# A change to a kernel

A Trainium2 kernel in raw Bass. Each change is traced through the code before it is run; then its result is given, and at the end why.

## The inputs

From the reference program:

~~~python
D_MODEL = 1024
BATCH = 1
SEQ = 512
DEPTH = 2
GRID_W = 64
CTX_LEN = 256
NORM_EPS = 1e-6
HEAD_DIM = D_MODEL // 16
GLA_HEADS = 4
GLA_DV = HEAD_DIM
GLA_DK = HEAD_DIM // 2
GLA_GATE_RANK = 16
GLA_TAU = 16.0
GLA_CHUNK = 64
NAT_HEADS = 4
NAT_DH = HEAD_DIM
NAT_WIN_R = 8
NAT_WIN_C = 16
DIFF_HEADS = 4
DIFF_DH = HEAD_DIM
Q_BLOCK = 128
ROPE_BASE = 10000.0
PEER_HEADS = 8
PEER_NKEYS = 128
PEER_EXPERTS = PEER_NKEYS * PEER_NKEYS
PEER_QDIM = 128
PEER_HALF = PEER_QDIM // 2
PEER_TOPK = 16
PEER_TOKEN_BLOCK = 128
GLA_WIDTH = GLA_HEADS * GLA_DV
NAT_WIDTH = NAT_HEADS * NAT_DH
DIFF_WIDTH = DIFF_HEADS * 2 * DIFF_DH
MIX_WIDTH = GLA_WIDTH + NAT_WIDTH + DIFF_WIDTH
PROJ_SIZES = (GLA_HEADS * GLA_DK, GLA_HEADS * GLA_DK, GLA_WIDTH, GLA_WIDTH, GLA_GATE_RANK, GLA_GATE_RANK,
              NAT_WIDTH, NAT_WIDTH, NAT_WIDTH, DIFF_WIDTH, DIFF_WIDTH, DIFF_WIDTH)
PROJ_WIDTH = sum(PROJ_SIZES)
kernel_name = "hybrid_gla_natten_diffattn_peer_dit"
def setup_inputs(seed: int = 0) -> dict:
    key = jax.random.key(seed)
    ks = jax.random.split(key, 21)
    D = D_MODEL
    def nrm(k, shape, s):
        return jax.random.normal(k, shape, jnp.float32) * s
    return {
        "x": nrm(ks[0], (BATCH, SEQ, D), 1.0),
        "c": nrm(ks[1], (BATCH, D), 1.0),
        "ctx": nrm(ks[2], (BATCH, CTX_LEN, D), 1.0),
        "c_ctx": nrm(ks[3], (D,), 1.0),
        "ada_w": nrm(ks[4], (DEPTH, D, 6 * D), 0.5 * D ** -0.5),
        "ada_b": nrm(ks[5], (DEPTH, 6 * D), 0.01),
        "norm1_g": 1.0 + nrm(ks[6], (DEPTH, D), 0.02),
        "norm2_g": 1.0 + nrm(ks[7], (DEPTH, D), 0.02),
        "w_in": nrm(ks[8], (DEPTH, D, PROJ_WIDTH), D ** -0.5),
        "gla_gate_up": nrm(ks[9], (DEPTH, 2, GLA_GATE_RANK, GLA_HEADS * GLA_DK), GLA_GATE_RANK ** -0.5),
        "gla_gate_b": 1.0 + nrm(ks[10], (DEPTH, 2, GLA_HEADS * GLA_DK), 0.1),
        "gla_norm_g": 1.0 + nrm(ks[11], (DEPTH, GLA_WIDTH), 0.02),
        "nat_rpb": nrm(ks[12], (DEPTH, NAT_HEADS, 2 * NAT_WIN_R - 1, 2 * NAT_WIN_C - 1), 0.1),
        "diff_lambda": nrm(ks[13], (DEPTH, 4, DIFF_DH), 0.1),
        "diff_norm_g": 1.0 + nrm(ks[14], (DEPTH, DIFF_WIDTH), 0.02),
        "w_out": nrm(ks[15], (DEPTH, MIX_WIDTH, D), MIX_WIDTH ** -0.5),
        "peer_wq": nrm(ks[16], (DEPTH, D, PEER_HEADS * PEER_QDIM), D ** -0.5),
        "peer_subkeys": nrm(ks[17], (DEPTH, 2, PEER_NKEYS, PEER_HALF), PEER_HALF ** -0.5),
        "peer_u": nrm(ks[18], (DEPTH, PEER_EXPERTS, D), D ** -0.5),
        "peer_v": nrm(ks[19], (DEPTH, PEER_EXPERTS, D), PEER_HEADS ** -0.5),
        "final_g": 1.0 + nrm(ks[20], (D,), 0.02),
    }
def setup_inputs(seed=0):
    import zlib
    import numpy as np
    out = dict(_drawn_inputs(seed))
    spreads = {}
    factors = {'ada_b': 3.184,
     'norm1_g': 5.821,
     'norm2_g': 15.387,
     'gla_gate_b': 5.074,
     'gla_norm_g': 8.0,
     'nat_rpb': 8.0,
     'diff_lambda': 5.866,
     'diff_norm_g': 37.867,
     'final_g': 8.747}
    for name, (base, spread) in spreads.items():
        noise = np.random.default_rng([zlib.crc32(name.encode()), seed]).standard_normal(out[name].shape)
        drawn = base * np.exp(spread * noise) if base else spread * noise
        out[name] = jnp.asarray(drawn.astype(out[name].dtype))
    for name, factor in factors.items():
        out[name] = (out[name] * factor).astype(out[name].dtype)
    return out
~~~

## The kernel

This version passes the check below. Parts that the changes do not touch are left out, as marked.

~~~python
from contextlib import ExitStack
from math import exp as _exp
import numpy as np
import concourse.bass as bass
from concourse import mybir
ALU = mybir.AluOpType
ACT = mybir.ActivationFunctionType
F32 = mybir.dt.float32
U8 = mybir.dt.uint8
U32 = mybir.dt.uint32
AX_X = mybir.AxisListType.X
P = 128
D = 1024
# ... lines 14 to 17 left out
NT = CT + LT
# ... lines 19 to 25 left out
HEADS = 4
# ... lines 27 to 29 left out
NLEV = len(LEVELS) + 1
# ... lines 31 to 39 left out
def shape_constants():
# ... lines 41 to 43 left out
    for a, pos in enumerate((t // GRID_W, t % GRID_W)):
# ... lines 45 to 49 left out
    levels = np.zeros((P, 2, NLEV, P), np.float32)
    for n, s in enumerate(LEVELS):
        same = j // (2 * s) == i // (2 * s)
        levels[:, 0, n] = same & (j // s % 2 == 0) & (i // s % 2 == 1)
        levels[:, 1, n] = same & (j // s % 2 == 1) & (i // s % 2 == 0)
    levels[:, :, NLEV - 1] = (i == j)[:, None]
# ... lines 56 to 60 left out
    return {
        "rope": rope.reshape(SEQ, 128), "levels": levels.reshape(P, 2 * NLEV * P),
# ... lines 63 to 188 left out
def norm_modulate(nc, m, l, gain, which, t0, HT, st, block, ht, rows_of, H=None, after=None, squares=True):
# ... lines 190 to 196 left out
    ev0, ev1 = ht
    tiles = list(range(t0, NT))
    n = len(tiles)
# ... lines 200 to 208 left out
    def _(act):
        for i, t in enumerate(tiles if squares else []):
# ... lines 211 to 215 left out
        for i, t in enumerate(tiles):
            act.wait_ge(trs, i + 1)
            nc.scalar.activation(HT[:, 0:4, t * P:(t + 1) * P], tr[:, i % 2, 0].rearrange("p (k n) -> p k n", n=P),
                                 ACT.Copy).then_inc(ev0, 1)
    @block.vector
    def _(dve):
# ... lines 222 to 236 left out
        def evacuate(i):
            t = tiles[i]
            dve.wait_ge(trs, i + 1)
            nc.vector.tensor_copy(HT[:, 4:8, t * P:(t + 1) * P],
                                  tr[:, i % 2, 1].rearrange("p (k n) -> p k n", n=P)).then_inc(ev1, 1)
        for i, t in enumerate(tiles):
# ... lines 243 to 246 left out
            if i:
                evacuate(i - 1)
        evacuate(n - 1)
    @block.gpsimd
    def _(pool):
        pool.wait_ge(shifts, 16 * len(streams))
        for i, t in enumerate(tiles):
# ... lines 254 to 257 left out
    def _(pe):
        for i, t in enumerate(tiles):
            pe.wait_ge(hb, i + 1)
            if i >= 2:
                pe.wait_ge(ev0, i - 1)
# ... lines 263 to 269 left out
def project(nc, m, l, HT, PR, scratch):
# ... lines 271 to 275 left out
    with Stage(nc, f"proj{l}") as st:
# ... lines 277 to 286 left out
        work = [(c, t) for c, (_, _, need) in enumerate(PROJ_CHUNKS) for t in range(NT) if need or not last or t >= CT]
        with nc.Block() as block:
# ... lines 289 to 307 left out
            def _(sp):
                for c, (c0, wd, _) in enumerate(PROJ_CHUNKS):
# ... lines 310 to 327 left out
            def _(act):
                if not first:
                    return
                for p, part in enumerate(PARTS):
# ... lines 332 to 337 left out
                for p, part in enumerate(PARTS):
# ... lines 339 to 342 left out
            def _(dve):
                for i, (c, t) in enumerate(work):
# ... lines 345 to 360 left out
def build(nc, a, out, stop=None, keep=None):
# ... lines 362 to 365 left out
    m.c_small, m.c_rope, m.c_levels = a["small"], a["rope"], a["levels"]
# ... lines 367 to 391 left out
def layer(nc, m, l, stop):
    t0 = CT if l == DEPTH - 1 else 0
    with nc.sbuf_tensor(f"Y{l}", [P, NT, D], F32) as Y:
        with nc.sbuf_tensor(f"PR{l}", [P, NT, PROJ], F32) as PR:
            with nc.sbuf_tensor(f"HT{l}", [P, KD, TOK], F32) as HT:
                project(nc, m, l, HT, PR, Y)
                if stop == "proj":
                    return
            gla(nc, m, l, PR, Y)
            if stop == "gla":
                return
            neighbourhood(nc, m, l, PR, Y)
            if stop == "nat":
                return
            differential(nc, m, l, PR, Y)
            if stop == "diff":
                return
        experts(nc, m, l, t0, Y)
# ... lines 410 to 416 left out
def gla(nc, m, l, PR, Y):
# ... lines 418 to 420 left out
    with ExitStack() as ctx:
# ... lines 422 to 428 left out
        gla_scores(nc, m, l, t0, PR, Y, QT, KT, B, QW, S, orders)
def gla_gates(nc, m, l, PR, QT, KT, B, QW, S, orders):
    with Stage(nc, f"gates{l}") as st:
# ... lines 432 to 446 left out
        with nc.Block() as block:
# ... lines 448 to 452 left out
            def _(pe):
# ... lines 454 to 478 left out
                for i, (d, n) in enumerate(steps):
# ... lines 480 to 488 left out
            def _(act):
                for t in range(NT):
                    act.wait_ge(trs, t + 1)
                    act.wait_ge(evg, t + 1)
                    nc.scalar.activation(KT[:, t * P:(t + 1) * P], tr[:, t % 2, P:2 * P], ACT.Copy).then_inc(evk, 1)
# ... lines 494 to 500 left out
                    nc.scalar.activation(e[:, d], e[:, d], ACT.Ln, bias=1.0).then_inc(lns, 1)
                    n += 2
                for d in range(2):
                    act.wait_ge(args, d + 1)
                    first, second = B[:, d, :, 1 - d:P + 1 - d], a[:, d].rearrange("p (t s) -> p t s", s=P)
                    e3, g3 = (x[:, d].rearrange("p (t s) -> p t s", s=P) for x in (e, g))
                    nc.scalar.activation(e3, first, ACT.Exp, scale=1.0 / TAU).then_inc(expw, 1)
                    nc.scalar.activation(g3, second, ACT.Exp, scale=1.0 / TAU).then_inc(expw, 1)
                    nc.scalar.activation(tot[:, d], B[:, d, :, P], ACT.Exp, scale=1.0 / TAU).then_inc(expd, 1)
                for i, (d, n) in enumerate(steps):
                    act.wait_ge(ktr, i + 1)
                    nc.scalar.activation(KN[:, d, orders[d][n]], tr[:, i % 2, 0:P], ACT.Copy).then_inc(kn, 1)
            @block.vector
            def _(dve):
                link = Chain(dve, chain)
                nc.vector.memset(ones[:], 1.0)
                nc.vector.memset(B[:, :, :, 0:1], 0.0)
                link(nc.vector.memset(S[:, :, 0], 0.0))
                dve.wait_ge(btr, 1)
                nc.vector.tensor_copy(bcol[:], acc[:, 0, 0:2]).then_inc(bready, 1)
                for t in range(NT):
                    dve.wait_ge(trs, t + 1)
                    nc.vector.tensor_scalar(QT[:, t * P:(t + 1) * P], tr[:, t % 2, 0:P], 32 ** -0.5, None, ALU.mult).then_inc(evq, 1)
                    nc.vector.tensor_copy(GT[:, :, t * P:(t + 1) * P], tr[0:16, t % 2, 2 * P:4 * P].rearrange(
                        "p (d n) -> p d n", d=2)).then_inc(evg, 1)
                dve.wait_ge(bready, 1)
                for d in range(2):
                    dve.wait_ge(zs, d + 1)
                    nc.vector.tensor_scalar(g[:, d], Z[:, d, 0:TOK], bcol[:, d:d + 1], None, ALU.add).then_inc(zbs, 1)
                for d in range(2):
                    dve.wait_ge(lns, d + 1)
                    link(nc.vector.scalar_tensor_tensor(out=g[:, d], in0=g[:, d], scalar=0.0, in1=e[:, d],
                                                        op0=ALU.min, op1=ALU.subtract))
                    for t in range(NT):
                        ins = nc.vector.tensor_tensor_scan(B[:, d, t, 1:P + 1], ones[:], g[:, d, t * P:(t + 1) * P], 0.0,
                                                           ALU.mult, ALU.add)
                    link(ins)
                    nc.vector.tensor_tensor(a[:, d].rearrange("p (t s) -> p t s", s=P),
                                            stretch(B[:, d, :, P:P + 1], P), B[:, d, :, 1 - d:P + 1 - d],
                                            ALU.subtract).then_inc(args, 1)
                dve.wait_ge(evq, NT)
                dve.wait_ge(evk, NT)
                for d in range(2):
                    entry, exit_ = (e, g) if d == 0 else (g, e)
                    dve.wait_ge(expw, 2 * d + 2)
                    nc.vector.tensor_tensor(KW[:, d], KT[:], exit_[:, d], ALU.mult).then_inc(kw, 1)
                    nc.vector.tensor_tensor(QW[:, d], QT[:], entry[:, d], ALU.mult)
                dve.wait_ge(expd, 2)
                for i, (d, n) in enumerate(steps):
                    t = orders[d][n]
                    dve.wait_ge(upd, i + 1)
                    nc.vector.tensor_tensor(U[:, d], acc[:, i % 2, 0:256], m.block, ALU.mult).then_inc(us, 1)
                    dve.wait_ge(us, i + 1)
                    link(nc.vector.scalar_tensor_tensor(out=S[:, d, n + 1], in0=S[:, d, n], scalar=tot[:, d, t:t + 1],
                                                        in1=U[:, d], op0=ALU.mult, op1=ALU.add))
def level_half(ap, s, half):
    return ap.rearrange("p (n a s) -> p n a s", a=2, s=s)[:, :, half]
def gla_scores(nc, m, l, t0, PR, Y, QT, KT, B, QW, S, orders):
# ... lines 559 to 565 stand in the diff
        QF = st.sb("QF", [P, NLEV - 1, P])
        Q = st.sb("Q", [P, 2, NLEV, HEADS, P])
        A = st.sb("A", [P, 2, HEADS, P])
        levels = A[:].rearrange("p b h i -> p (b h) i")
        sc = st.ps("sc", [P, BANKS, 512])
        O = st.ps("O", [P, 2, 512])
        loaded = st.sem("loaded")
        masked, zeroed, subs, absd, decays, khat, qf, qexp, scs, cps, outs, ev0, ev1, chain = (st.sem(x) for x in (
            "masks", "zeroed", "subs", "absd", "decays", "khat", "qf", "qexp", "scores", "copies", "outs", "ev0", "ev1", "chain"))
        head_rows = [slice(32 * h, 32 * h + 32) for h in range(HEADS)]
        with nc.Block() as block:
            @block.sync
            def _(sp):
                for d in range(2):
                    if d:
                        sp.wait_ge(masked, d)
                    sp.dma_start(levels, m.c_levels.rearrange("p (d n i) -> p d n i", d=2, n=NLEV)[:, d]).then_inc(loaded, 16)
            @block.scalar
            def _(act):
                def decay(n):
                    F = K[:, n % 3]
                    act.wait_ge(subs, (n + 1) * len(LEVELS))
                    nc.scalar.activation(F, F, ACT.Abs).then_inc(absd, 1)
                    act.wait_ge(absd, n + 1)
# ... lines 590 to 597 stand in the diff
                        nc.scalar.activation(Q[rows, n % 2, NLEV - 1, h], QT[rows, t * P:(t + 1) * P], ACT.Copy)
                    act.wait_ge(qf, n + 1)
                    for h, rows in enumerate(head_rows):
                        ins = nc.scalar.activation(Q[rows, n % 2, 0:NLEV - 1, h], QF[rows], ACT.Copy)
# ... lines 602 to 624 stand in the diff
            @block.tensor
            def _(pe):
                def output(n):
                    d, t = tiles[n]
                    pe.wait_ge(cps, NLEV * (n + 1))
                    if n >= 2:
                        pe.wait_ge(*((ev0, n - 1) if n - 2 < n_dir else (ev1, n - 1 - n_dir)))
                    nc.tensor.matmul(O[:, n % 2, 0:256], QW[:, d, t * P:(t + 1) * P], S[:, d, orders[d].index(t)],
                                     start=True, stop=False, skip_group_check=True)
                    for h in range(HEADS):
                        mm = nc.tensor.matmul(O[:, n % 2, 64 * h:64 * h + 64], A[:, n % 2, h], PR[:, t, GV + 64 * h:GV + 64 * h + 64],
                                              start=False, stop=h == HEADS - 1, skip_group_check=True)
                    mm.then_inc(outs, 1)
                for n, (d, t) in enumerate(tiles):
                    pe.wait_ge(khat, n + 1)
                    pe.wait_ge(qexp, n + 1)
                    for lv in range(NLEV):
                        k = n * NLEV + lv
                        if k >= BANKS:
                            pe.wait_ge(cps, k - BANKS + 1)
                        q = Q[:, n % 2, lv].rearrange("p h i -> p (h i)")
                        if lv < NLEV - 1:
                            nc.tensor.matmul(sc[:, k % BANKS, 0:256], K[:, n % 3, lv], level_half(q, LEVELS[lv], 1 - d),
                                             start=True, stop=True).then_inc(scs, 1)
                        else:
                            nc.tensor.matmul(sc[:, k % BANKS], KT[:, t * P:(t + 1) * P], q, start=True, stop=True).then_inc(scs, 1)
                    if n:
                        output(n - 1)
                output(len(tiles) - 1)
            @block.vector
            def _(dve):
                link = Chain(dve, chain)
                def difference(n, lv):
                    d, t = tiles[n]
                    s = LEVELS[lv]
                    if n >= 3 and lv == 0:
                        dve.wait_ge(scs, NLEV * (n - 2))
                    b = B[:, d, t, 1 - d:P + 1 - d].rearrange("p (n s) -> p n s", s=2 * s)
                    border = b[:, :, s - 1:s] if d == 0 else b[:, :, s:s + 1]
                    nc.vector.tensor_tensor(K[:, n % 3, lv].rearrange("p (n s) -> p n s", s=2 * s),
                                            b, stretch(border, 2 * s), ALU.subtract).then_inc(subs, 1)
                def operands(n):
                    t = tiles[n][1]
                    dve.wait_ge(decays, n + 1)
                    if n:
                        dve.wait_ge(qexp, n)
                    nc.vector.tensor_tensor(QF[:], K[:, n % 3], bcast(QT[:, t * P:(t + 1) * P], 1, NLEV - 1),
                                            ALU.mult).then_inc(qf, 1)
                def evacuate(n):
                    d, t = tiles[n]
                    if d == 1:
                        dve.wait_ge(outs, n + 1)
                        if n == n_dir:
                            dve.wait_ge(ev0, n_dir)
                        nc.vector.tensor_tensor(Y[:, t, 0:256], Y[:, t, 0:256], O[:, n % 2, 0:256], ALU.add).then_inc(ev1, 1)
                for n in range(2):
# ... lines 681 to 686 stand in the diff
                        dve.wait_ge(outs, n - 1)
                    if n % n_dir < 2:
                        link(nc.vector.memset(A[:, n % 2], 0.0))
                    for lv in range(NLEV):
                        k = n * NLEV + lv
                        dve.wait_ge(scs, k + 1)
                        into = A[:, n % 2].rearrange("p h i -> p (h i)")
                        if lv < NLEV - 1:
                            s = LEVELS[lv]
                            into = level_half(into, s, 1 - d).rearrange("p (h n) s -> p h n s", h=HEADS)
                            mask = bcast(level_half(masks[:, d, lv], s, 1 - d), 1, HEADS)
                            src = sc[:, k % BANKS, 0:256].rearrange("p (h n s) -> p h n s", h=HEADS, s=s)
                        else:
                            into = A[:, n % 2]
                            mask = bcast(masks[:, d, lv], 1, HEADS)
                            src = sc[:, k % BANKS].rearrange("p (h i) -> p h i", h=HEADS)
                        if lv:
                            dve.wait_ge(cps, k)
                        nc.vector.copy_predicated(into, mask, src).then_inc(cps, 1)
                        if lv < NLEV - 1 and n + 2 < len(tiles):
# ... lines 707 to 714 stand in the diff
def differential(nc, m, l, PR, Y):
    attention(nc, m, l, PR, Y, "diff")
def attention(nc, m, l, PR, Y, kind):
    diff = kind == "diff"
    maps = 2 if diff else 1
    last = l == DEPTH - 1
    CQ = 4 if diff else 2
    q0, k0, v0 = (DQ, DK, DV) if diff else (NQ, NK, NV)
    dv = 128 if diff else 64
    y0 = 512 if diff else 256
    tq = CT if last else 0
    units = [(t, h) for t in range(tq, NT) for h in range(HEADS)]
    keys = [TOK if t >= CT else CTX for t, _ in units]
    wide = [int(n == TOK) for n in keys]
    N = len(units)
    first_wide = wide.index(1)
    with Stage(nc, f"{kind}{l}") as st:
        QT, KT = st.sb("QT", [P, CQ, 2, TOK]), st.sb("KT", [P, CQ, TOK])
        E = st.sb("E", [P, 2, maps, TOK])
        AT = st.sb("AT", [P, 2, TOK])
        stat = st.sb("stat", [P, 3, 16])
        S = st.ps("S", [P, 2, 1024])
        tr = st.ps("tr", [P, 2, 512])
        O = st.ps("O", [P, 2, 512])
        names = ("prep", "evq", "evk", "scores", "negs", "exps", "sums", "chain", "probs", "trs", "eva", "evb", "outs",
                 "oev")
        prep, evq, evk, scores, negs, exps, sums, chain, probs, trs, eva, evb, outs, oev = (st.sem(x) for x in names)
        loads, zeroed = st.sem("loads"), st.sem("zeroed")
        if diff:
            lam = st.sb("lam", [P, 4, 64])
            lamv = st.sb("lamv", [P, 8])
            rstat = m.rstat
            sq = st.sb("sq", [P, P])
            lams, lexp = st.sem("lams"), st.sem("lexp")
        else:
            bias = st.sb("bias", [P, HEADS, 16, GRID_W])
# ... lines 751 to 757 stand in the diff
            g_gains, g_silus, g_chain, g_mean, g_root = (st.sem(x) for x in ("ggains", "gsilus", "gchain", "gmean", "groot"))
            rotary, biases, biased, pchain = st.sem("rotary"), st.sem("biases"), st.sem("biased"), st.sem("pchain")
        with nc.Block() as block:
            @block.sync
            def _(sp):
                if diff:
                    sp.dma_start(lam[:].rearrange("p a b -> p (a b)"), row_bcast(
                        m.a["diff_lambda"][l:l + 1].rearrange("l a b -> l (a b)")[0])).then_inc(loads, 16)
                    return
                sp.dma_start(g_gain[:], row_bcast(m.a["gla_norm_g"][l])).then_inc(g_gains, 16)
                sp.dma_start(rope[:], m.c_rope.rearrange("(t p) c -> p t c", p=P)).then_inc(rotary, 16)
                sp.wait_ge(m.rpb_in, 32)
                row = m.rpb_pad[0:1]
                for half in range(2):
                    for h in range(HEADS):
                        src = bass.AP(row.tensor, (l * HEADS + h) * 15 * GRID_W * P + GRID_W - 1, [[P - 1, GRID_W], [GRID_W * P, 15], [1, GRID_W]])
                        sp.dma_start(bias[GRID_W * half:GRID_W * half + GRID_W, h, half:half + 15], src).then_inc(biases, 16)
            @block.gpsimd
            def _(pool):
                if diff:
                    return
                link = Chain(pool, pchain)
                pool.wait_ge(biases, 128)
                b = bias[:, :, 1:15]
                for h in range(HEADS):
                    nc.gpsimd.tensor_tensor(b[:, h], b[:, h], bcast(m.window, 1, 14), ALU.add).then_inc(biased, 1)
                pool.wait_ge(rotary, 16)
                for t in range(CT, NT):
                    cos = bcast(rope[:, t - CT, 0:64], 1, 8)
                    sin = rope[:, t - CT, 64:128].rearrange("p (a h f) -> p a h f", a=2, h=2)
                    for c0 in (DQ, DK):
                        x = PR[:, t, c0:c0 + 512]
                        xm = x.rearrange("p (g f) -> p g f", f=64)
                        nc.gpsimd.tensor_tensor(r1[:].rearrange("p (g f) -> p g f", f=64), xm, cos, ALU.mult)
                        for half in range(2):
                            src = x.rearrange("p (g a h f) -> p g a h f", g=8, a=2, h=2)[:, :, :, 1 - half]
                            dst = r2[:].rearrange("p (g a h f) -> p g a h f", g=8, a=2, h=2)[:, :, :, half]
                            ins = nc.gpsimd.tensor_tensor(dst, src, bcast(sin[:, :, half], 1, 8), ALU.mult)
                        link(ins)
                        link(nc.gpsimd.tensor_tensor(x, r1[:], r2[:], ALU.add))
            @block.tensor
            def _(pe):
                for t in range(NT):
                    if t >= 2:
                        pe.wait_ge(evq, t - 1)
                        pe.wait_ge(evk, t - 1)
                    for c in range(CQ):
                        mm = nc.tensor.transpose(S[:, t % 2, 512 + c * P:512 + (c + 1) * P], PR[:, t, k0 + c * P:k0 + (c + 1) * P], m.ident)
                    for c in range(CQ if t >= tq else 0):
                        mm = nc.tensor.transpose(S[:, t % 2, c * P:(c + 1) * P], PR[:, t, q0 + c * P:q0 + (c + 1) * P], m.ident)
                    mm.then_inc(prep, 1)
                pe.wait_ge(evq, NT)
                pe.wait_ge(evk, NT)
                pe.wait_ge(zeroed, 2)
                def score(u):
                    t, h = units[u]
                    for j in range(maps):
                        g = maps * u + j
# ... lines 816 to 822 left out
                def output(u):
# ... lines 824 to 830 left out
                    for c in range(nk):
                        mm = nc.tensor.matmul(O[:, u % 2, 0:dv], AT[:, u % 2, c * P:(c + 1) * P],
                                              PR[:, c, v0 + h * dv:v0 + (h + 1) * dv], start=c == 0, stop=c == nk - 1)
                    mm.then_inc(outs, 1)
                score(0)
                for u, (t, h) in enumerate(units):
# ... lines 837 to 850 left out
            def _(act):
                for t in range(NT):
# ... lines 853 to 856 left out
                    for half in range(2):
                        rows = slice(64 * half, 64 * half + 64)
                        ins = nc.scalar.activation(QT[rows, :, half, t * P:(t + 1) * P],
                                                   S[rows, t % 2, 0:CQ * P].rearrange("p (c n) -> p c n", n=P),
                                                   ACT.Copy, scale=64 ** -0.5)
# ... lines 862 to 882 left out
                def final(u):
                    t, h = units[u]
                    act.wait_ge(outs, u + 1)
                    factor = stat[:, u % 3, 8:9]
                    nc.scalar.activation(Y[:, t, y0 + h * dv:y0 + (h + 1) * dv], O[:, u % 2, 0:dv], ACT.Copy, scale=factor)
                    if u:
                        act.wait_ge(oev, u)
                    nc.scalar.activation(sq[:, 0:dv], O[:, u % 2, 0:dv], ACT.Square, scale=factor,
                                         accum_out=rstat[:, 0, u:u + 1]).then_inc(oev, 1)
                exponentials(0)
                for u in range(N):
# ... lines 894 to 896 left out
                    if u >= 2:
                        act.wait_ge(outs, u - 1)
                    n = min(keys[u], 512)
                    nc.scalar.activation(AT[:, u % 2, 0:n], tr[:, 0, 0:n], ACT.Copy).then_inc(eva, 1)
                    if diff and u >= 2:
                        final(u - 2)
                    if not diff and u == SILU_AT:
                        nc.scalar.activation(g_silu[:, tq:NT], PR[:, tq:NT, GR:GR + 256], ACT.Silu).then_inc(g_silus, 1)
                    if not diff and u == ROOT_AT:
# ... lines 906 to 911 left out
            def _(dve):
                link = Chain(dve, chain)
                nc.vector.memset(QT[64:128, :, 0], 0.0).then_inc(zeroed, 1)
                nc.vector.memset(QT[0:64, :, 1], 0.0).then_inc(zeroed, 1)
# ... lines 916 to 928 left out
                def maxima(u):
                    t, h = units[u]
                    s, r, nk = u % 2, u % 3, keys[u]
                    for j in range(maps):
# ... lines 933 to 938 left out
                        if u == first_wide:
# ... lines 940 to 945 left out
                def combine(u):
                    s, r, nk = u % 2, u % 3, keys[u]
                    dve.wait_ge(exps, maps * (u + 1))
                    if u >= 3:
                        dve.wait_ge(oev, u - 2)
                    if diff:
                        link(nc.vector.reciprocal(stat[:, r, 8:10], stat[:, r, 4:6]))
                        link(nc.vector.scalar_tensor_tensor(out=stat[:, r, 10:11], in0=stat[:, r, 4:5], scalar=stat[:, r, 9:10],
                                                            in1=lamv[:, 5:6], op0=ALU.mult, op1=ALU.mult))
                        nc.vector.scalar_tensor_tensor(out=E[:, s, 0, 0:nk], in0=E[:, s, 1, 0:nk], scalar=stat[:, r, 10:11],
                                                       in1=E[:, s, 0, 0:nk], op0=ALU.mult, op1=ALU.add).then_inc(probs, 1)
                    elif wide[u]:
                        link(nc.vector.tensor_tensor(stat[:, r, 6:7], stat[:, r, 4:5], stat[:, r, 5:6], ALU.add))
                        link(nc.vector.reciprocal(stat[:, r, 8:9], stat[:, r, 6:7]))
                    else:
                        link(nc.vector.reciprocal(stat[:, r, 8:9], stat[:, r, 4:5]))
                def final(u):
                    t, h = units[u]
                    dve.wait_ge(outs, u + 1)
                    nc.vector.tensor_scalar(Y[:, t, y0 + h * dv:y0 + (h + 1) * dv], O[:, u % 2, 0:dv], stat[:, u % 3, 8:9],
                                            None, ALU.mult).then_inc(oev, 1)
                done = None if diff else Chain(dve, g_chain)
                def gla_output(step):
                    o, n = Y[:, tq:NT, 0:256], n_out * HEADS
                    if step == 0:
                        done(nc.vector.tensor_tensor(g_sq[:, tq:NT], o, o, ALU.mult))
                    elif step == 1:
                        done(nc.vector.tensor_reduce(g_stat[:, 0, 0:n], g_sq[:, tq:NT].rearrange("p t (h v) -> p (t h) v", v=64),
                                                     AX_X, ALU.add))
                    elif step == 2:
                        nc.vector.tensor_scalar(g_stat[:, 1, 0:n], g_stat[:, 0, 0:n], 1.0 / 64, EPS, ALU.mult, ALU.add).then_inc(g_mean, 1)
                    elif step == 3:
                        dve.wait_ge(g_gains, 16)
                        done(nc.vector.tensor_tensor(o, o, bcast(g_gain[:], 1, n_out), ALU.mult))
                    elif step == 4:
                        dve.wait_ge(g_silus, 1)
                        done(nc.vector.tensor_tensor(o, o, g_silu[:, tq:NT], ALU.mult))
                    elif step == 5:
                        dve.wait_ge(g_root, 1)
                        done(nc.vector.reciprocal(g_stat[:, 3, 0:n], g_stat[:, 2, 0:n]))
                    else:
                        for i in range(n_out):
                            oh = Y[:, tq + i, 0:256].rearrange("p (h v) -> p h v", v=64)
                            nc.vector.tensor_tensor(oh, oh, stretch(g_stat[:, 3, i * HEADS:(i + 1) * HEADS].rearrange(
                                "p (h o) -> p h o", o=1), 64), ALU.mult)
                maxima(0)
                for u in range(N):
                    if diff:
                        combine(u)
                    if u + 1 < N:
                        maxima(u + 1)
                    if not diff:
                        combine(u)
                    if wide[u]:
                        dve.wait_ge(trs, u + 1)
                        if u >= 2:
                            dve.wait_ge(outs, u - 1)
                        nc.vector.tensor_copy(AT[:, u % 2, 512:TOK], tr[:, 1, 0:256]).then_inc(evb, 1)
                    if not diff and u >= 2:
                        final(u - 2)
                    if not diff and u in G_STEPS:
                        gla_output(u - G_STEPS[0])
                if not diff:
                    final(N - 2)
                    final(N - 1)
def finish(nc, m, out):
    with Stage(nc, "finish") as st:
        g, junk, stat, y = st.sb("g", [P, D]), st.sb("junk", [P, D]), st.sb("stat", [P, 4, LT]), st.sb("y", [P, LT, D])
        rows, ssq, mean, root, inv, ys, stored = (st.sem(x) for x in ("rows", "ssq", "mean", "root", "inv", "y", "stored"))
        with nc.Block() as block:
            @block.sync
            def _(sp):
                sp.dma_start(g[:], row_bcast(m.a["final_g"])).then_inc(rows, 16)
                for t in range(LT):
                    sp.wait_ge(ys, t + 1)
                    sp.dma_start(out[0, t * P:(t + 1) * P], y[:, t]).then_inc(stored, 16)
                sp.wait_ge(stored, 16 * LT)
            @block.scalar
            def _(act):
                for t in range(LT):
                    if t:
                        act.wait_ge(ssq, t)
                    nc.scalar.activation(junk[:], m.X[:, CT + t], ACT.Square, accum_out=stat[:, 0, t:t + 1]).then_inc(ssq, 1)
                act.wait_ge(mean, 1)
                nc.scalar.activation(stat[:, 2], stat[:, 1], ACT.Sqrt).then_inc(root, 1)
            @block.vector
            def _(dve):
                dve.wait_ge(ssq, LT)
                nc.vector.tensor_scalar(stat[:, 1], stat[:, 0], 1.0 / D, EPS, ALU.mult, ALU.add).then_inc(mean, 1)
                dve.wait_ge(root, 1)
                nc.vector.reciprocal(stat[:, 3], stat[:, 2]).then_inc(inv, 1)
                dve.wait_ge(inv, 1)
                dve.wait_ge(rows, 16)
                for t in range(LT):
                    nc.vector.scalar_tensor_tensor(out=y[:, t], in0=m.X[:, CT + t], scalar=stat[:, 3, t:t + 1], in1=g[:],
                                                   op0=ALU.mult, op1=ALU.mult).then_inc(ys, 1)
def key_place(ps, n, half):
    return ps[:, half, n % 2 * NKEYS:(n % 2 + 1) * NKEYS]
def key_scores(nc, pe, s, sems, ps, step, queries):
    if step:
        pe.wait_ge(sems.searched, 2 * step)
    for n in range(2 * step, 2 * step + 2):
        h = n % PH
        for half in range(2):
            rows = slice(64 * half, 64 * half + 64)
            mm = nc.tensor.matmul(key_place(ps, n, half), queries[rows, h],
                                  s.sub[rows], start=True, stop=True)
    mm.then_inc(sems.keyed, 1)
def search(nc, dve, link, s, sems, ps, n):
    h = n % PH
    dve.wait_ge(sems.keyed, n // 2 + 1)
    val, idx = s.val[:, :, h], s.idx[:, :, h]
    score = [key_place(ps, n, half) for half in range(2)]
    for half in range(2):
        ins = nc.vector.max(val[:, half, 0:8], score[half])
    at = link.mark(ins)
    yield
    link.hold(at)
    for half in range(2):
        nc.vector.max_index(idx[:, half, 0:8], val[:, half, 0:8], score[half])
        ins = nc.vector.match_replace(s.rest[:, half], val[:, half, 0:8], score[half], NEG)
    ins.then_inc(sems.searched, 1)
# ... lines 1068 to 1152 left out
def experts(nc, m, l, t0, Y):
    tiles = list(range(t0, NT))
    T = len(tiles)
# ... lines 1156 to 1174 left out
    with Stage(nc, f"experts{l}") as st:
# ... lines 1176 to 1178 left out
        s.H = Y
# ... lines 1180 to 1216 left out
        means, roots, normed, coefs, ytrs, turns, ev0, ev1, prods, scaled1, added1 = (st.sem(x) for x in (
            "means", "roots", "normed", "coefs", "subtr", "turns", "ev0", "ev1", "prods", "resid", "xadded"))
        squared, mean, root, hs, qprods, qev, subbed = (st.sem(x) for x in (
            "squared", "mean", "root", "h", "qprods", "qev", "subbed"))
        dots, gelus, weights, sums, scaled, zeroed, gates = (st.sem(x) for x in (
            "dots", "gelus", "weights", "vsums", "scaled", "zeroed", "gates"))
# ... lines 1223 to 1228 left out
        place = {what: n for n, what in enumerate(order)}
# ... lines 1230 to 1232 left out
        def turned_into(kind, i):
            return turn_out[:, i % 2] if kind == "y" else HT[:, :, tiles[i] * P:(tiles[i] + 1) * P]
# ... lines 1235 to 1245 left out
        with nc.Block() as block:
# ... lines 1247 to 1277 left out
            def _(sp):
# ... lines 1279 to 1286 left out
                for x, stream in enumerate(norm_streams):
                    sp.dma_start(sc[:, x], row_bcast(mod_row(m, l, 1 - stream, 4))).then_inc(coef_in, 16)
                for x, stream in enumerate(norm_streams):
# ... lines 1290 to 1314 left out
            def _(act):
                def evacuate(kind, i):
                    act.wait_ge(turns, place[kind, i] + 1)
                    nc.scalar.activation(turned_into(kind, i)[:, 0:4], turn[:, 0].rearrange("p (k n) -> p k n", n=P),
                                         ACT.Copy).then_inc(ev0, 1)
                def square(i):
                    act.wait_ge(added1, 2 * i + 2)
                    nc.scalar.activation(Y[:, tiles[i]], m.X[:, tiles[i]], ACT.Square, accum_out=stat[:, 0, i:i + 1]).then_inc(squared, 1)
# ... lines 1323 to 1325 left out
                def queries(i):
                    for b, bank in enumerate(query_banks(i)):
                        act.wait_ge(qprods, 2 * i + b + 1)
                        nc.scalar.activation(s.QT[:, tiles[i], 4 * b:4 * b + 4], bank.rearrange("p (h n) -> p h n", n=P),
                                             ACT.Copy).then_inc(qev, 1)
                act.wait_ge(means, 1)
                nc.scalar.activation(rstat[:, 2, 0:n_heads], rstat[:, 1, 0:n_heads], ACT.Sqrt).then_inc(roots, 1)
                evacuate("y", 0)
                evacuate("y", 1)
                square(0)
                square_root(0)
                evacuate("h", 0)
                queries(0)
                for i in range(1, T):
                    for what in between[i]:
                        evacuate(*what)
                    square(i)
                    square_root(i)
                evacuate("h", T - 1)
# ... lines 1345 to 1349 left out
                nc.scalar.activation(s.spread, stretch(zero, P * 32), ACT.Copy).then_inc(zeroed, 1)
                for j in range(T + 1):
                    if j:
# ... lines 1353 to 1357 left out
                        act.wait_ge(zeroed, 1)
                        act.wait_ge(sums, GROUPS * (j - 1))
                        for c in range(GROUP):
                            into = bass.AP(s.spread.tensor, s.spread.offset + c * 32 * 32, [[KD * TOK, P], [33, 32]])
                            ins = nc.scalar.activation(into, tr[:, P + 32 * c:P + 32 * c + 32], ACT.Copy)
# ... lines 1363 to 1366 left out
            def _(pe):
                def transposes(kind, i):
                    n = place[kind, i]
                    if n:
                        pe.wait_ge(ev0, n)
# ... lines 1372 to 1374 left out
                    for k in range(KD):
                        if kind == "y" and k == KD // 2:
                            pe.wait_ge(normed, i + 1)
                        mm = nc.tensor.transpose(turn[:, k // 4, (k % 4) * P:(k % 4 + 1) * P],
                                                 Y[:, tiles[i], k * P:(k + 1) * P], m.ident)
                    mm.then_inc(turns, 1)
                def project_out(i, half):
                    n = place["y", i]
                    pe.wait_ge(ev0, n + 1)
# ... lines 1384 to 1392 left out
                def queries(i):
                    n = place["h", i]
                    pe.wait_ge(ev0, n + 1)
# ... lines 1396 to 1398 left out
                    for b, bank in enumerate(query_banks(i)):
# ... lines 1400 to 1403 left out
                        for c in range(4):
                            h = 4 * b + c
                            for k in range(KD):
                                mm = nc.tensor.matmul(bank[:, c * P:(c + 1) * P], wq[:, k, h * P:(h + 1) * P],
                                                      HT[:, k, tiles[i] * P:(tiles[i] + 1) * P], start=k == 0, stop=k == KD - 1)
                        mm.then_inc(qprods, 1)
                def scores(i, step):
                    if step == 0:
                        pe.wait_ge(qev, 2 * i + 2)
                    key_scores(nc, pe, s, sems, ps, 4 * i + step, s.QT[:, tiles[i]])
# ... lines 1414 to 1443 left out
                for G in range((FIRST_V + V_ALL) // GROUP):
                    j, g = G // GROUPS, G % GROUPS
                    if j + 1 < T and g in STEP_AT:
                        scores(j + 1, STEP_AT.index(g))
                    if j == 0 and g in QUERIES_AT and QUERIES_AT.index(g) + 2 < T:
                        queries(QUERIES_AT.index(g) + 2)
                    if more and j < CHUNKS // 4 and g in MOD_AT:
                        i = 4 * j + MOD_AT.index(g)
# ... lines 1452 to 1487 left out
            def _(dve):
                link = Chain(dve, sems.chain)
                def norm_heads(i):
                    t = tiles[i]
                    for h in range(HEADS):
                        o = Y[:, t, 512 + h * 128:640 + h * 128]
# ... lines 1494 to 1496 left out
                def evacuate(kind, i):
                    dve.wait_ge(turns, place[kind, i] + 1)
                    nc.vector.tensor_copy(turned_into(kind, i)[:, 4:8], turn[:, 1].rearrange("p (k n) -> p k n", n=P)).then_inc(ev1, 1)
                def residual(i):
                    t = tiles[i]
# ... lines 1502 to 1508 left out
                def normalise(i):
                    t = tiles[i]
                    x = norm_streams.index(0 if t < CT else 1)
# ... lines 1512 to 1516 left out
                    link(nc.vector.scalar_tensor_tensor(out=Y[:, t], in0=m.X[:, t], scalar=stat[:, 1, i:i + 1], in1=sc[:, x],
                                                        op0=ALU.mult, op1=ALU.mult))
                    nc.vector.tensor_tensor(Y[:, t], Y[:, t], sh[:, x], ALU.add).then_inc(hs, 1)
# ... lines 1520 to 1523 left out
                def tile(i, n):
                    pieces(n)
                    residual(i)
                    for what in between[i]:
                        evacuate(*what)
# ... lines 1529 to 1537 left out
                evacuate("y", 0)
                norm_heads(2)
                norm_heads(3)
                evacuate("y", 1)
# ... lines 1542 to 1549 left out
                evacuate("h", 0)
# ... lines 1551 to 1559 left out
                evacuate("h", T - 1)
                for _ in finding:
                    pass
                def add_out(j):
# ... lines 1564 to 1566 left out
                    stream = 1 if tiles[j] < CT else 0
# ... lines 1568 to 1571 left out
                    link(nc.vector.tensor_tensor(m.X[:, tiles[j]], m.X[:, tiles[j]], s.part_out, ALU.add))
# ... lines 1573 to 1578 left out
                for j in range(T):
                    finding = retrieve(nc, dve, link, s, sems, ps, l, j + 1, (j + 1) % 2) if j + 1 < T else iter(())
                    adding = add_out(j - 2) if j >= 2 else iter(())
                    for k in range(SLOTS):
                        n = j * SLOTS + k
                        dve.wait_ge(ug[n % RING], 16 * (n // RING + 1))
                        nc.vector.tensor_tensor_reduce(out=s.U[:, n % RING], in0=s.U[:, n % RING], in1=s.H[:, tiles[j]],
# ... lines 1586 to 1596 left out
                        if more and k in MOD_ADD:
                            i = 2 * j + MOD_ADD.index(k)
# ... lines 1599 to 1620 left out
~~~

## The check

Each version is built for the chip and then run in the instruction-level simulator with its race detector on. The run must end, and the outputs must be finite and agree with the reference within bounds. A version can fail by a data race, a semaphore race, a deadlock, NaN or inf, wrong values, a read of memory that it has not written, or a refusal by the build. The simulator fills memory that was never written with NaN and refuses most reads of bytes that still belong to an earlier tile. The race detector takes semaphore waits and drains, with what follows from them, as order. Queue order serves between TensorE's matmuls and transposes, except in the row-tile case below; on another engine it does not order a compute instruction's write after an earlier compute instruction's read, whatever the distance. It also counts as data races, when nothing orders them, two engines on one PSUM bank and 32-partition quadrant, reads included; two matmuls from different row tiles of one tiling mode into one bank and quadrant; and two Pool instructions in which different Q7 cores both read or both write the same 16 partitions, the cores being counted from each operand's start partition. A wait on an engine's compute instruction covers its earlier compute instructions. Most reads of SBUF or PSUM bytes last written under another tensor's name are refused, padding included.

## Change 1, to the kernel above

~~~diff
--- before.py
+++ after.py
@@ -559,7 +559,7 @@
     tiles = [(d, t) for d in range(2) for t in range(t0, NT)]
     n_dir = NT - t0
     BANKS = 6
-    OPERANDS_AT = 1
+    OPERANDS_AT, EVACUATE_AT = 1, 3
     with Stage(nc, f"glascore{l}") as st:
         masks = st.sb("masks", [P, 2, NLEV, P], U8)
         K = st.sb("K", [P, 3, NLEV - 1, P])
@@ -590,8 +590,8 @@
                     nc.scalar.activation(F, F, ACT.Exp, scale=-1.0 / TAU).then_inc(decays, 1)
                 def expand(n):
                     t = tiles[n][1]
-                    if n == 0:
-                        act.wait_ge(zeroed, 1)
+                    if n < 2:
+                        act.wait_ge(zeroed, n + 1)
                     if n >= 2:
                         act.wait_ge(scs, NLEV * (n - 1))
                     for h, rows in enumerate(head_rows):
@@ -602,23 +602,21 @@
                     ins.then_inc(qexp, 1)
                 decay(0)
                 decay(1)
-                for d in range(2):
-                    act.wait_ge(loaded, 16 * (d + 1))
-                    nc.scalar.activation(masks[:, d], levels, ACT.Copy).then_inc(masked, 1)
-                    if d == 0:
-                        expand(0)
-                for n, (d, t) in enumerate(tiles):
+                expand(0)
+                for n in range(len(tiles)):
                     if n + 1 < len(tiles):
                         expand(n + 1)
                     if n + 2 < len(tiles):
                         decay(n + 2)
-                    if d == 0:
-                        act.wait_ge(outs, n + 1)
-                        nc.scalar.activation(Y[:, t, 0:256], O[:, n % 2, 0:256], ACT.Copy).then_inc(ev0, 1)
+                    if 0 < n <= n_dir:
+                        act.wait_ge(outs, n)
+                        nc.scalar.activation(Y[:, tiles[n - 1][1], 0:256], O[:, (n - 1) % 2, 0:256], ACT.Copy).then_inc(ev0, 1)
             @block.gpsimd
             def _(pool):
-                nc.gpsimd.memset(Q[:], 0.0).then_inc(zeroed, 1)
+                nc.gpsimd.memset(Q[:, 0], 0.0).then_inc(zeroed, 1)
                 for n, (d, t) in enumerate(tiles):
+                    if n == 1:
+                        nc.gpsimd.memset(Q[:, 1], 0.0).then_inc(zeroed, 1)
                     pool.wait_ge(qf, n + 1)
                     nc.gpsimd.tensor_tensor(K[:, n % 3], K[:, n % 3], bcast(KT[:, t * P:(t + 1) * P], 1, NLEV - 1),
                                             ALU.mult).then_inc(khat, 1)
@@ -681,6 +679,9 @@
                     for lv in range(NLEV - 1):
                         difference(n, lv)
                 operands(0)
+                for d in range(2):
+                    dve.wait_ge(loaded, 16 * (d + 1))
+                    nc.vector.tensor_copy(masks[:, d], levels).then_inc(masked, 1)
                 dve.wait_ge(masked, 2)
                 for n, (d, t) in enumerate(tiles):
                     if n >= 2:
@@ -707,8 +708,9 @@
                             difference(n + 2, lv)
                         if lv == OPERANDS_AT and n + 1 < len(tiles):
                             operands(n + 1)
-                    if n:
-                        evacuate(n - 1)
+                        if lv == EVACUATE_AT and n >= 2:
+                            evacuate(n - 2)
+                evacuate(len(tiles) - 2)
                 evacuate(len(tiles) - 1)
 def neighbourhood(nc, m, l, PR, Y):
     attention(nc, m, l, PR, Y, "nat")
@@ -751,7 +753,8 @@
             SB = st.sb("SB", [P, 2, SEQ])
             rope = st.sb("rope", [P, LT, P])
             r1, r2 = st.sb("r1", [P, 512]), st.sb("r2", [P, 512])
-            G_STEPS, SILU_AT, ROOT_AT = range(2, 9), 1, 6
+            G_STEPS = range(first_wide + 2, first_wide + 16, 2)
+            SILU_AT, ROOT_AT = 1, G_STEPS[4]
             n_out = NT - tq
             g_gain, g_silu, g_sq = st.sb("ggain", [P, 256]), st.sb("gsilu", [P, NT, 256]), st.sb("gsq", [P, NT, 256])
             g_stat = st.sb("gstat", [P, 4, NT * HEADS])
~~~

### Trace

1. The diff, hunk by hunk.
 - Constants: `EVACUATE_AT = 3` is added.
 - `expand`: the `zeroed` wait covers n = 0 and n = 1, with values 1 and 2.
 - Scalar body: the mask copies leave; evacuation of O (2 banks) into Y moves to the next trip.
 - Pool: the memset of Q is split into `Q[:, 0]` and `Q[:, 1]`.
 - Vector prologue: it now copies `levels` (stored in A) to `masks`, incrementing `masked`.
 - Vector loop: `evacuate(n - 2)` at lv 3, with two evacuations at the end.
 - nat attention: `G_STEPS`, `SILU_AT` and `ROOT_AT` are redefined; these schedule `gla_output` on g_sq, g_stat, g_silu and Y.

2. Is lv 3 always reached? A is [128, 2, 4, 128], so `levels` has 8 rows of 128, and it must match `masks[:, d]` of NLEV rows. Hence NLEV = 8, and lv 3 occurs once per tile.

3. Zeroing of Q. Pool runs memset `Q[:, 0]` (zeroed 1), waits qf 1, multiplies K slot 0, then memsets `Q[:, 1]` (zeroed 2). Scalar's `expand(0)` waits 1 and `expand(1)` waits 2 before its first write into `Q[rows, 1, ...]`. Could this cycle? qf 1 comes from `operands(0)`, which needs only decays 1, and Scalar issues `decay(0)` before any expand. No cycle. From n = 2 the wait is `scs` at 8(n-1), covering PE's reads of that slot.

4. Masks. Sync loads d = 0. Vector waits loaded 16, copies, and increments masked to 1; Sync waits masked 1 and overwrites `levels`; Vector waits loaded 32 and increments masked to 2. The two DMAs share `loaded`, but the second is issued only after the first's full 16 was observed, so the shared-count hazard that the Trainium skill's DMA page describes does not arise. `dve.wait_ge(masked, 2)` then stands before both the memset of A and the first read of masks. An F32-to-U8 `tensor_copy` in SBUF is a cast, which VectorE performs. The waits removed from Scalar guarded its own reads of `levels`, which Vector now makes behind its own waits.

5. Scalar evacuation. At n = 1 it waits outs 1 and copies `O[:, 0]`, giving ev0 = 1; at n = n_dir it copies tile n_dir-1. PE's `output(2)`, issued in trip 3, waits ev0 1, so bank 0 is free by then. Does Scalar's later position block PE? outs 1 follows PE's trip-1 scores, which need khat 2 and qexp 2; qexp 2 comes from `expand(1)` in Scalar trip 0. In a middle trip, n = 4, Scalar does `expand(5)`, `decay(6)`, then waits outs 4, which needs only scores of tile 4. No loop closes back.

6. Vector evacuation. With n_dir = 6 (layer 0, 12 tiles), `evacuate(6)` runs in trip 8 at lv 3. It waits outs 7, already waited at the trip's start (`outs, n - 1`), and ev0 6, given in Scalar trip 6. PE's `output(8)` waits ev1 1 and is issued after the scores of tile 9; Vector reaches `evacuate(6)` before needing those scores. At the end the loop has done up to tile 9; `evacuate(10)` and `evacuate(11)` follow. `output(11)` waits ev1 4, tiles 6 to 9, which are evacuated by trip 11. O's two banks alternate, and reuse is always gated by ev0 or ev1. This stage holds.

7. The nat hunk. Layer 0: tq = 0, CT = 2 tiles of context (CTX 256), 4 heads, so first_wide = 8, N = 24, and `G_STEPS = range(10, 24, 2)` is 10, 12, 14, 16, 18, 20, 22. The last layer has first_wide = 0, giving 2, 4, ..., 14 with N = 16. Every entry lies inside the loop, and there are seven entries for the seven steps.

8. How is an entry turned into a step number? The caller, outside every hunk, is `if not diff and u in G_STEPS:` then `gla_output(u - G_STEPS[0])`. With the old `range(2, 9)` the argument was 0, 1, 2, ..., 6. With stride 2 it becomes 0, 2, 4, 6, 8, 10, 12. Nothing divides by two, and `gla_output` compares `step` directly.

9. Layer 0 by hand.
 - u = 10: step 0, g_sq = o*o.
 - u = 12: step 2, `nc.vector.tensor_scalar(g_stat[:, 1, 0:n], g_stat[:, 0, 0:n], ...)`.
 - u = 14: step 4, the silu product.
 - u = 16, 18, 20 and 22: steps 6, 8, 10 and 12, all falling to the `else`, multiplying Y by `g_stat[:, 3]`.

 Steps 1, 3 and 5 never run.

10. Does anything else write `g_stat[:, 0]` before u = 12? The printed writer is only `tensor_reduce(g_stat[:, 0, 0:n], ...)` in step 1, now skipped. The tensor is newly allocated in this stage by `g_stat = st.sb("gstat", ...)`. The Scalar lines near `ROOT_AT` are left out; at `ROOT_AT = G_STEPS[4]`, u = 18 here, they run well after u = 12 and by their name make the root in row 2. So columns 0 to 23 of row 0 are read at u = 12 with no printed write. They hold either bytes of an earlier stage's tensor, since HT and the gla tensors have been released, or NaN fill. Either way the read is of memory this tensor never wrote.

11. Later consequences. `g_stat[:, 3]`, written only by step 5's reciprocal, is also read unwritten at u = 16, before u = 18 where the root is even taken. The gain is never applied, and the in-place multiply runs four times instead of once. Step 4's wait on `g_silus` is met because `SILU_AT = 1`. Skipping step 5's wait on `g_root` removes a wait, so no deadlock appears.

12. Weighing. The glascore changes close at `dve.wait_ge(masked, 2)`, the two `zeroed` waits and the ev0/ev1 gates. The stride-2 schedule with an undivided step number is certain on every schedule. Its first effect is the read of unwritten `g_stat[:, 0]` at u = 12 in layer 0's nat stage. NaN in the output or wrong values would only be consequences, and repeated in-place products come later still. The forecast is a refused read of unwritten or stale bytes.

Verdict before the run: it reads memory that it has not written, or goes out of bounds (chance of passing: 3 in 100).

### Result

The version read memory that it had not written, or went out of bounds.

~~~text
RuntimeError: Attempt to read data for sbuf tensor nat0_gstat (id: 60) accessed memory that's potentially conflicting with
  - glascore0_Q (line 73, 
~~~

## Trying a fix

Step 8 found this: stride 2 reaches `gla_output` undivided. The message's `nat0_gstat` (id 60) is step 10's unwritten row; `glascore0_Q` (line 73, then cut) owned those bytes. The repair passes each entry's position; dividing by two would hard-code the stride.

~~~diff
--- before.py
+++ after.py
@@ -1008,5 +1008,5 @@
                         final(u - 2)
                     if not diff and u in G_STEPS:
-                        gla_output(u - G_STEPS[0])
+                        gla_output(G_STEPS.index(u))
                 if not diff:
                     final(N - 2)
~~~

The seven entries now give steps 0 to 6 in both layers, so the reduction writes row 0 before step 2 reads it, and the reciprocal fills row 3 before the last product. `ROOT_AT` falls at step 4, after `g_mean` and before step 5 waits on `g_root`, so no cycle appears. The remaining risk is a race in the glascore hunk that the refused read hid; its waits on `masked`, `zeroed`, `ev0` and `ev1` appear complete. Chance of passing: 92 in 100.

The patched version passed the check.

The run confirms that both layers build, run and agree with the reference with `gla_output(G_STEPS.index(u))`; it was not run on a chip. The patch cures the fault and gives up nothing: spacing and moved evacuations stay. Neither run tested a glascore hunk alone. The message names the tensor that was read but not the row, so row 0 comes from the code. The forecast's order around `ROOT_AT` rests partly on left-out lines. No other printed line converts `G_STEPS`.

## Why change 1 failed

The check's rule decides: most reads of SBUF or PSUM bytes last written under another tensor's name are refused, this one among them. Before the change, `range(2, 9)` had stride 1, so the subtraction itself gave steps 0 to 6.

A chip would be harmed too, by the code (not run): the normalisation would use stale bytes, the gain would be skipped, and the final multiply would run four times on Y.

The trace in hindsight. Step 8 decided it, by testing the unchanged call against the new stride; step 9's list of trips and step 10's missing writer hold as well. Step 5's "needs only scores of tile 4" is too narrow, since `output(3)` also waits `cps` 32 and `ev0` 2; neither depends on Scalar's evacuation in trip 4, so its conclusion stands.

Step 10 left open whether the bytes were an earlier tensor's or NaN fill; the message points to an earlier tensor's. Its remark that the Scalar work at `ROOT_AT` makes row 2 rested on left-out lines and a name. Step 11's further faults are absent from the patched version, which runs every step once. That version also keeps the glascore changes closed in steps 2 to 6, and it passed with them in place.

To carry over. When a change alters the stride of a range that schedules numbered steps, evaluate every expression that turns a loop index back into a step number, including unchanged ones outside the diff, and check that each step still runs once and before its readers.
